# A change to a kernel

A Trainium2 kernel in raw Bass. Each change is traced through the code before it is run; then its result is given, and at the end why.

## The inputs

From the reference program:

~~~python
D_MODEL = 1024
BATCH = 1
SEQ = 2048
DEPTH = 1
N_META = 16
RWKV_WIDTH = D_MODEL // 2
HEAD_DIM = 64
RWKV_HEADS = RWKV_WIDTH // HEAD_DIM
W_LORA = 64
A_LORA = 64
G_LORA = 128
RWKV_PROJ = 3 * RWKV_WIDTH + W_LORA + A_LORA + G_LORA
RWKV_SPLITS = [RWKV_WIDTH, 2 * RWKV_WIDTH, 3 * RWKV_WIDTH, 3 * RWKV_WIDTH + W_LORA, 3 * RWKV_WIDTH + W_LORA + A_LORA]
GN_EPS = 64e-5
S5_WIDTH = D_MODEL // 2
S5_GROUP = 16
S5_GROUPS = S5_WIDTH // S5_GROUP
S5_STATE = 64
N_BRANCH = 2
PROJ_WIDTH = RWKV_PROJ + S5_WIDTH + N_BRANCH * D_MODEL
D_FF = 2816
CONV_W = 3
RMS_EPS = 1e-6
kernel_name = "rwkv7_s5_gated_hybrid_block"
~~~

The reference program's inputs, by name, type and shape:

~~~text
x: float32 [1, 2048, 1024]
meta_tokens: float32 [16, 1024]
norm_mix_pre: float32 [1, 1024]
norm_mix_post: float32 [1, 1024]
w_in: float32 [1, 1024, 4352]
rwkv_shift_mu: float32 [1, 1792]
rwkv_w0: float32 [1, 512]
rwkv_w_up: float32 [1, 64, 512]
rwkv_a0: float32 [1, 512]
rwkv_a_up: float32 [1, 64, 512]
rwkv_g_up: float32 [1, 128, 512]
rwkv_k_k: float32 [1, 512]
rwkv_k_a: float32 [1, 512]
rwkv_r_k: float32 [1, 8, 64]
rwkv_ln_gain: float32 [1, 512]
rwkv_ln_bias: float32 [1, 512]
rwkv_w_branch: float32 [1, 512, 1024]
s5_lambda_re: float32 [1, 32, 64]
s5_lambda_im: float32 [1, 32, 64]
s5_log_dt: float32 [1, 32]
s5_b_re: float32 [1, 32, 64, 16]
s5_b_im: float32 [1, 32, 64, 16]
s5_c_re: float32 [1, 32, 16, 64]
s5_c_im: float32 [1, 32, 16, 64]
s5_d: float32 [1, 512]
s5_w_glu: float32 [1, 512, 2048]
w_out: float32 [1, 1024, 1024]
norm_ffn_pre: float32 [1, 1024]
norm_ffn_post: float32 [1, 1024]
ffn_w_up: float32 [1, 1024, 5632]
ffn_conv_w: float32 [1, 3, 2816]
ffn_conv_b: float32 [1, 2816]
ffn_w_down: float32 [1, 2816, 1024]
~~~

## The kernel

This version passes the check below. Parts that the changes do not touch are left out, as marked.

~~~python
import math
from contextlib import ExitStack
import concourse.bass as bass
from concourse import mybir
F32 = mybir.dt.float32
F32R = mybir.dt.float32r
BF16 = mybir.dt.bfloat16
ALU = mybir.AluOpType
ACT = mybir.ActivationFunctionType
P = 128
D_MODEL, SEQ, N_META = 1024, 2048, 16
T = N_META + SEQ
KD = D_MODEL // P
SLOTS = 2
RMS_EPS, GN_EPS = 1e-6, 64e-5
RWKV_WIDTH, HEAD_DIM = D_MODEL // 2, 64
PAIRS = RWKV_WIDTH // P
RWKV_PROJ = 3 * RWKV_WIDTH + 256
CHUNK = 64
CHUNKS = -(-T // CHUNK)
ROLE_A, ROLE_B, ROLE_K, ROLE_R, ROLE_V = range(5)
S5_GROUPS, S5_GROUP, S5_STATE = 32, 16, 64
S5_CHUNK = P // S5_GROUP
# ... lines 24 to 30 stand in the diff
N_BLOCKS = 6
N_TOK = T // N_BLOCKS
COLUMNS = (("mu", M_RWKV), ("w0", PAIRS), ("a0", PAIRS), ("k_k", PAIRS), ("k_a", PAIRS), ("r_k", PAIRS), ("ln_g", PAIRS),
           ("ln_b", PAIRS), ("mix_pre", KD), ("ffn_pre", KD), ("conv_w", CONV_W * M_FF), ("conv_b", M_FF))
COL = {name: sum(n for _, n in COLUMNS[:j]) for j, (name, _) in enumerate(COLUMNS)}
N_COLS = sum(n for _, n in COLUMNS)
ROUNDER = 1.5 * 2.0 ** 23
def two_pi_parts():
    parts, rest = [], 2 * math.pi
    for bits in (8, 10):
        unit = 2.0 ** (math.floor(math.log2(rest)) - bits + 1)
        parts.append(math.floor(rest / unit) * unit)
        rest -= parts[-1]
    return parts + [rest]
TWO_PI_PARTS = two_pi_parts()
def norm_transpose(nc, name, sems, psum, src, x_hi, x_lo, gain, ident):
    rows_loaded, squares_done, std_ready, rstd_ready, rows_normed, turned, gained_ready, hi_ready, lo_ready, \
        eps_ready = sems(name, [("rows_loaded", 2), "squares_done", "std_ready", "rstd_ready", "rows_normed",
                                "turned", "gained_ready", "hi_ready", "lo_ready", "eps_ready"])
    with ExitStack() as ctx:
        sb = lambda n, shape, dt: ctx.enter_context(nc.sbuf_tensor(f"{name}_{n}", shape, dt))
        rows = sb("rows", [NT_ROWS, SLOTS, D_MODEL], F32)
        normed = sb("normed", [NT_ROWS, SLOTS, D_MODEL], F32)
        squares = sb("squares", [NT_ROWS, SLOTS, D_MODEL], BF16)
        stat = sb("stat", [NT_ROWS, SLOTS, 3], F32)
        eps = sb("eps", [NT_ROWS, 1], F32)
        gained = sb("gained", [P, SLOTS, KD, NT_ROWS], F32)
        block = ctx.enter_context(nc.Block())
        PAIRS_OF_TILES = T // NT_ROWS // SLOTS
        def turned_ps(u):
            return psum[:, 2 * u:2 * u + 2, 0:4 * NT_ROWS].rearrange("p b (k t) -> p b k t", k=4)
        LAST = PAIRS_OF_TILES - 1
# ... lines 63 to 74 left out
        def _(sp):
            with sp.Fori(0, PAIRS_OF_TILES) as i:
                for u in range(SLOTS):
                    sp.wait_ge(rows_normed, 2 * i + u + 1)
                    sp.dma_start(rows[:, u, :], src[bass.ds((2 * i + u) * NT_ROWS, NT_ROWS), :]).then_inc(rows_loaded[u], 16)
        @block.scalar
        def _(act):
            nc.scalar.preload_act_table(ACT.Sqrt)
            act.wait_ge(eps_ready, 1)
            def statistics(s, u, i):
                act.wait_ge(rows_loaded[u], 16 * i + 16)
                act.wait_ge(rows_normed, s + 1)
                nc.scalar.activation(squares[:, u, :], rows[:, u, :], ACT.Square, accum_out=stat[:, u, 0:1]).then_inc(squares_done, 1)
                act.wait_ge(squares_done, s + 1)
                nc.scalar.activation(stat[:, u, 1:2], stat[:, u, 0:1], ACT.Sqrt, scale=1.0 / D_MODEL, bias=eps[:]).then_inc(std_ready, 1)
            def split(s, u, i):
                act.wait_ge(gained_ready, s + 1 + SLOTS)
                nc.scalar.activation(x_hi[:, :, bass.ds(s * NT_ROWS, NT_ROWS)], gained[:, u], ACT.Copy).then_inc(hi_ready, 1)
            tiles(act, statistics, split)
        @block.vector
        def _(dve):
# ... lines 96 to 99 left out
            def norm(s, u, i):
# ... lines 101 to 103 left out
                dve.wait_ge(turned, s + 1)
                nc.vector.tensor_scalar(normed[:, u, :], rows[:, u, :], stat[:, u, 2:3], None, ALU.mult).then_inc(rows_normed, 1)
            def split(s, u, i):
                dve.wait_ge(turned, s + 1 + SLOTS)
                dve.wait_ge(lo_ready, s + 1)
                nc.vector.tensor_tensor(gained[:, u].rearrange("p (b k) t -> p b k t", b=2), turned_ps(u),
                                        gain.rearrange("p (b k) -> p b k", b=2).unsqueeze(3).broadcast_to([P, 2, 4, NT_ROWS]), ALU.mult).then_inc(gained_ready, 1)
                dve.wait_ge(hi_ready, s + 1)
                nc.vector.tensor_tensor(x_lo[:, :, bass.ds(s * NT_ROWS, NT_ROWS)], gained[:, u],
                                        x_hi[:, :, bass.ds(s * NT_ROWS, NT_ROWS)].bitcast(F32), ALU.subtract).then_inc(lo_ready, 1)
            tiles(dve, norm, split)
        @block.tensor
        def _(pe):
            pe.sem_inc(turned, SLOTS)
            with pe.Fori(0, PAIRS_OF_TILES) as i:
                for u in range(SLOTS):
                    pe.wait_ge(rows_normed, 2 * i + u + 1 + SLOTS)
                    pe.wait_ge(gained_ready, 2 * i + u + 1)
                    for k in range(KD):
# ... lines 123 to 132 stand in the diff
        w_hi = sb("w_hi", [P, SLOTS, KD, P], F32R)
        w_lo = sb("w_lo", [P, SLOTS, KD, P], F32R)
# ... lines 135 to 166 stand in the diff
                        store(2 * i - 2 + u, u)
            for u in range(SLOTS):
                store_gate(2 * LAST + u, u)
            for u in range(SLOTS):
                sp.wait_ge(stored[u], 16 * (M_RWKV + M_GATE) // 2 + 16)
# ... lines 172 to 178 stand in the diff
                    pe.wait_ge(evacuated, m * N_BLOCKS + n + 1)
                    cols = slice(n * N_TOK, (n + 1) * N_TOK)
                    for k in range(KD):
                        for w, x in ((w_hi, x_hi), (w_hi, x_lo), (w_lo, x_hi)):
                            mm = nc.tensor.matmul(psum[:, n, 0:N_TOK], w[:, u, k, :], x[:, k, cols],
                                                  start=(k == 0 and w is w_hi and x is x_hi), stop=(k == KD - 1 and w is w_lo))
                    mm.then_inc(products_done, 1)
            tile_loop(pe, tile)
        @block.scalar
        def _(act):
            act.sem_inc(evacuated, N_BLOCKS)
            act.wait_ge(pad_ready, 1)
            def split(m, i, u):
                if u == 0 and isinstance(i, int) and i > LAST:
                    return
                act.wait_ge(weight_loaded[u], 16 * i + 16)
# ... lines 195 to 209 stand in the diff
            tile_loop(act, tile)
        @block.vector
        def _(dve):
            nc.vector.memset(pre[:, :, 0:2], 0.0).then_inc(pad_ready, 1)
            dve.sem_inc(split_lo, SLOTS)
            dve.sem_inc(mixed_ready, SLOTS)
            def split(m, i, u):
                if u == 0 and isinstance(i, int) and i > LAST:
                    return
                dve.wait_ge(weight_loaded[u], 16 * i + 16)
# ... lines 220 to 322 stand in the diff
    def __call__(self, instruction):
        instruction.then_inc(self.sem, 1)
        self.n += 1
def s5_scan(nc, name, sems, psum, params, u_in, y_out, ident):
    G, H, C, N = S5_GROUPS, S5_GROUP, S5_CHUNK, S5_CHUNKS
    HG = G // 2
    J = C + 1
    names = ["params_loaded", "act_small", "small_ready", "u_loaded", "tables_built", "e_turned", "e_ready", "kernel_done",
             "kernel_ready", "toeplitz_loaded", "toeplitz_ready", "zeroed", "injected", "inject_used", "state_ready",
             "y_done", "y_ready", "y_turned", "y_flat", "stored", "dve_done", "factors_ready", "pool_done", "out_built"]
    (params_loaded, act_small, small_ready, u_loaded, tables_built, e_turned, e_ready, kernel_done,
     kernel_ready, toeplitz_loaded, toeplitz_ready, zeroed, injected, inject_used, state_ready,
     y_done, y_ready, y_turned, y_flat, stored, dve_done, factors_ready, pool_done, out_built) = sems(name, names)
    with ExitStack() as ctx:
        sb = lambda n, shape, dt=F32: ctx.enter_context(nc.sbuf_tensor(f"{name}_{n}", shape, dt))
# ... lines 338 to 373 left out
        block = ctx.enter_context(nc.Block())
# ... lines 375 to 380 left out
        def _(sp):
            for tile, key in ((lam_re, "lam_re"), (lam_im, "lam_im"), (log_dt, "log_dt"), (skip, "skip"),
                              (b_re, "b_re"), (b_im, "b_im"), (c_re, "c_re"), (c_im, "c_im")):
                sp.dma_start(tile[:], params[key]).then_inc(params_loaded, 16)
            for half in range(2):
                sp.wait_ge(y_done, half * HG)
                sp.dma_start(u[:], u_in[:, half * HG:(half + 1) * HG, :]).then_inc(u_loaded, 16)
                sp.wait_ge(kernel_ready, half + 1)
                sp.wait_ge(zeroed, 1)
                for tau in range(C):
                    sp.dma_start(toeplitz[tau * H:(tau + 1) * H, :, tau * H:], kernel_t[:, :, 0:P - tau * H]).then_inc(toeplitz_loaded, 16)
                for kt in range(2):
                    sp.wait_ge(y_flat, 6 * (2 * half + kt + 1))
                    sp.dma_start(y_out[2 * half + kt], y_cols[:, kt, :]).then_inc(stored, 16)
            sp.wait_ge(stored, 64)
        @block.gpsimd
        def _(pool):
# ... lines 398 to 400 left out
            for half in range(2):
# ... lines 402 to 412 left out
                nc.gpsimd.tensor_tensor(in_2[:], in_2[:], in_tmp[:], ALU.subtract).then_inc(tables_built, 1)
                pool.wait_ge(tables_built, half + 1)
        @block.scalar
        def _(act):
# ... lines 417 to 424 left out
            for half in range(2):
                for j in range(2):
                    act.wait_ge(e_turned, 2 * half + j + 1)
                    nc.scalar.activation(in_t[:, j].rearrange("p (b g) c -> p b (g c)", b=4), psum[:, 4 * j:4 * j + 4, :], ACT.Copy).then_inc(e_ready, 1)
# ... lines 429 to 434 left out
                for kt in range(2):
                    for ct in range(CT):
                        for th in range(2):
# ... lines 438 to 441 left out
                            first = ct * NT_ROWS * C + th * 4
                            dst = y_cols[:, kt, ct * NT_ROWS * C:(ct + 1) * NT_ROWS * C].rearrange("p (c a) -> p a c", a=C)[:, 4 * th:4 * th + 4, :]
                            nc.scalar.activation(dst, psum[:, 6 + e % 2, 0:4 * NT_ROWS].rearrange("p (a c) -> p a c", a=4), ACT.Copy).then_inc(y_flat, 1)
        @block.vector
        def _(dve):
# ... lines 447 to 556 left out
            for half in range(2):
# ... lines 558 to 593 left out
                for g in range(HG):
                    last = nc.vector.scalar_tensor_tensor(toeplitz[:, g, :], ident, skip[:, half * HG + g:half * HG + g + 1], toeplitz[:, g, :], ALU.mult, ALU.add)
# ... lines 596 to 673 left out
def rwkv_prepare(nc, name, sems, psum, proj, lora, cols, prep, bonus_out, gate_out, chunk_decay):
# ... lines 675 to 692 left out
    WIDE = SPAN[0]
    with ExitStack() as ctx:
        sb = lambda n, shape, dt=F32: ctx.enter_context(nc.sbuf_tensor(f"{name}_{n}", shape, dt))
# ... lines 696 to 698 left out
        sig, a, cs, cs_prev, kk, work, bonus, gate = (sb(n, [P, 2, WIDE]) for n in
# ... lines 700 to 705 left out
        block = ctx.enter_context(nc.Block())
        col = lambda key, j: cols[:, COL[key] + j:COL[key] + j + 1]
        def units(first=0, last=UNITS):
# ... lines 709 to 716 left out
        def _(sp):
            tokens = lambda h: slice(START[h], START[h] + SPAN[h])
            def load(s, j, h, n):
                if s >= RKV_SLOTS:
                    sp.wait_ge(bonus_ready, s - RKV_SLOTS + 1)
                sp.dma_start(rkv[:, s % RKV_SLOTS, :, 0:n], proj[j:3 * PAIRS:PAIRS, :, tokens(h)].rearrange("a p t -> p a t")).then_inc(loaded[s % RKV_SLOTS], 16)
# ... lines 723 to 878 left out
def rwkv_chunks(nc, name, sems, psum, prep, v_dram, chunk_decay, masks_dram, bonus_dram, gate_dram, cols, y_out, ident):
# ... lines 880 to 888 left out
    with ExitStack() as ctx:
        sb = lambda n, shape, dt=F32: ctx.enter_context(nc.sbuf_tensor(f"{name}_{n}", shape, dt))
# ... lines 891 to 909 left out
        block = ctx.enter_context(nc.Block())
# ... lines 911 to 932 left out
        def _(sp):
            sp.dma_start(masks[:], masks_dram).then_inc(masks_loaded, 16)
            def load(r, v, t0, n, sem):
                for h in range(2):
                    rows = slice(h * 64, (h + 1) * 64)
                    src = (prep[r] if r < 4 else v_dram)[:, rows, bass.ds(t0, n)]
                    sp.dma_start(roles[rows, v, r, :, h, S - n:S], src.rearrange("j p t -> p j t")).then_inc(sem[v], 16)
# ... lines 940 to 1198 left out
        def _(act):
# ... lines 1200 to 1216 left out
            def u_out(c):
# ... lines 1218 to 1220 left out
            def y_out_of(c):
                at(act, y_done, 1, c, 1)
                done(act, normed, 2, c)
                for h in range(2):
                    rows = slice(h * 64, (h + 1) * 64)
# ... lines 1226 to 1232 left out
            def y_flat_out(c):
                at(act, y_turned, 1, c, 2)
                for h in range(2):
                    rows = slice(h * 64, (h + 1) * 64)
# ... lines 1237 to 1275 left out
def branch_mix(nc, name, sems, psum, ya_dram, yb_dram, w_tiles, gates, mix_out):
    act_loaded, act_split_hi, act_split_lo, weight_loaded, split_hi, split_lo, products_done, sig_ready, mul_done, \
        za_used, mixed_ready, gates_loaded, stored = sems(name, [
            ("act_loaded", 2), "act_split_hi", "act_split_lo", "weight_loaded", "split_hi", "split_lo", "products_done",
            "sig_ready", "mul_done", "za_used", "mixed_ready", ("gates_loaded", 2), ("stored", 2)])
    with ExitStack() as ctx:
        sb = lambda n, shape, dt: ctx.enter_context(nc.sbuf_tensor(f"{name}_{n}", shape, dt))
        y_hi = sb("y_hi", [P, 2, K4, T], F32R)
        y_lo = sb("y_lo", [P, 2, K4, T], F32R)
        weight = sb("weight", [P, 3, K4, P], F32)
        w_hi = sb("w_hi", [P, SLOTS, 3, K4, P], F32R)
        w_lo = sb("w_lo", [P, SLOTS, 3, K4, P], F32R)
        sig = sb("sig", [P, SLOTS, N_TOK], F32)
        term = sb("term", [P, SLOTS, N_TOK], F32)
        gate = sb("gate", [P, 2, T], F32)
        mixed = sb("mixed", [P, SLOTS, T], F32)
        raw_a = sb("raw_a", [P, K4, N_TOK], F32)
        raw = (mixed[:, 1, 0:K4 * N_TOK].rearrange("p (k t) -> p k t", k=K4), raw_a[:])
        block = ctx.enter_context(nc.Block())
        LAST = KD // 2 - 1
        def tile_loop(eng, body, first=0):
            with eng.Fori(first, LAST) as i:
                for u in range(SLOTS):
                    body(2 * i + u, i, u)
            for u in range(SLOTS):
                body(2 * LAST + u, LAST, u)
# ... lines 1302 to 1304 left out
        def _(sp):
# ... lines 1306 to 1312 left out
            def load_gates(m, h):
                cols = slice(h * (T // 2), (h + 1) * (T // 2))
# ... lines 1315 to 1320 left out
            def store(m, u):
# ... lines 1322 to 1345 left out
        def _(pe):
            pe.sem_inc(products_done, SLOTS * 3 * N_BLOCKS)
            def tile(m, i, u):
                pe.wait_ge(split_hi, m + 1)
                pe.wait_ge(split_lo, m + 1)
                for n in range(N_BLOCKS):
                    for j in range(3):
# ... lines 1353 to 1361 left out
                        for k in range(K4):
                            src = 0 if part == 0 else 1
                            cols = slice(n * N_TOK, (n + 1) * N_TOK)
# ... lines 1365 to 1370 left out
        def _(act):
            act.sem_inc(sig_ready, SLOTS)
            def split(m, u):
                if isinstance(m, int) and m >= KD:
                    return
                act.wait_ge(weight_loaded, 16 * m + 16)
                act.wait_ge(products_done, (m + 1) * 3 * N_BLOCKS)
                nc.scalar.activation(w_hi[:, u], weight[:], ACT.Copy).then_inc(split_hi, 1)
# ... lines 1379 to 1384 left out
            def tile(m, i, u):
                split(m + 1, 1 - u)
                for n in range(N_BLOCKS):
                    if isinstance(m, int) and m == 0 and n + 1 < N_BLOCKS:
                        split_activations(n + 1)
                    act.wait_ge(products_done, ((m + SLOTS) * N_BLOCKS + n) * 3 + 1)
                    act.wait_ge(za_used, m * N_BLOCKS + n + 1)
                    nc.scalar.activation(sig[:, n % 2, :], psum[:, bank(n, 0), 0:N_TOK], ACT.Sigmoid).then_inc(sig_ready, 1)
# ... lines 1393 to 1396 left out
        def _(dve):
# ... lines 1398 to 1400 left out
            def split(m, u):
                if isinstance(m, int) and m >= KD:
                    return
                dve.wait_ge(split_hi, m + 1)
                nc.vector.tensor_tensor(w_lo[:, u], weight[:], w_hi[:, u].bitcast(F32), ALU.subtract).then_inc(split_lo, 1)
            split(0, 0)
            def split_activations(n):
                for b in range(2):
                    cols = slice(n * N_TOK, (n + 1) * N_TOK)
# ... lines 1410 to 1412 left out
            def tile(m, i, u):
                split(m + 1, 1 - u)
                dve.wait_ge(stored[u], 16 * i + 16)
                for n in range(N_BLOCKS):
                    cols = slice(n * N_TOK, (n + 1) * N_TOK)
# ... lines 1418 to 1433 left out
def token_projection(nc, name, sems, psum, acts, first_col, w_dram, k_tiles, passes, gain, residual, out, out_first, meta_tile, next_norm=None):
    TILES = SEQ // P
    LAST = TILES // 2 - 1
# ... lines 1437 to 1440 left out
        squares_done, std_ready, rstd_ready, scaled, finished, stored, gain_loaded, eps_ready = sems(name, [
            ("weight_loaded", RAW), "w_hi_done", "w_lo_done", "k_done", "acts_loaded", "acts_hi", "acts_lo",
            "evacuated", ("rows_loaded", 2), "summed", "squares_done", "std_ready", "rstd_ready", "scaled", "finished",
            ("stored", 2), "gain_loaded", "eps_ready"])
    row_squares_done, row_std_ready, row_rstd_ready, row_normed, turned, turned_out = sems(name + "_next", [
        "row_squares_done", "row_std_ready", "row_rstd_ready", "row_normed", "turned", "turned_out"])
    with ExitStack() as ctx:
        sb = lambda n, shape, dt: ctx.enter_context(nc.sbuf_tensor(f"{name}_{n}", shape, dt))
        w_hi = sb("w_hi", [P, k_tiles, D_MODEL], F32R)
        w_lo = sb("w_lo", [P, k_tiles, D_MODEL], F32R)
# ... lines 1451 to 1454 left out
        rows = sb("rows", [P, SLOTS, D_MODEL], F32)
# ... lines 1456 to 1460 left out
        if next_norm:
            next_x, next_gain, ident = next_norm
# ... lines 1463 to 1465 left out
        block = ctx.enter_context(nc.Block())
        def tiles(eng, ahead, body, part, first=0):
# ... lines 1468 to 1491 left out
        def _(sp):
# ... lines 1493 to 1501 left out
            def store(r, u, n, token):
# ... lines 1503 to 1539 left out
        def _(pe):
            pe.sem_inc(k_done, k_tiles)
            for part in range(passes):
                def products(s, r, u, i, n, token):
                    pe.wait_ge(acts_hi, s + 1)
                    pe.wait_ge(acts_lo, s + 2)
                    pe.wait_ge(evacuated, s + 1)
                    for k in range(k_tiles):
                        pe.wait_ge(w_lo_done, part * k_tiles + k + 1)
                        for h in range(2):
                            for a, w in ((a_hi, w_hi), (a_hi, w_lo), (a_lo, w_hi)):
                                mm = nc.tensor.matmul(psum[0:n, 2 * u + h, :], a[:, u, k, 0:n], w[:, k, h * HALF:(h + 1) * HALF],
                                                      start=(k == 0 and a is a_hi and w is w_hi), stop=(k == k_tiles - 1 and a is a_lo))
                        mm.then_inc(k_done, 1)
                def turn(s, r, u, i, n, token):
                    pe.wait_ge(row_normed, r + 1 + SLOTS)
                    pe.wait_ge(turned_out, r + 1)
                    for k in range(KD):
                        mm = nc.tensor.transpose(psum[:, 4 + 2 * u + k // 4, k % 4 * P:k % 4 * P + n], row_normed_buf[0:n, u, k * P:(k + 1) * P], ident[0:n, 0:n])
                    mm.then_inc(turned, 1)
# ... lines 1560 to 1566 left out
        def _(act):
# ... lines 1568 to 1571 left out
            for part in range(passes):
                def split(s, r, u, i, n, token):
                    act.wait_ge(acts_loaded, 16 * s + 16)
                    act.wait_ge(k_done, s * k_tiles if not isinstance(s, int) or s > 1 else k_tiles)
                    nc.scalar.activation(a_hi[:, u, :, 0:n], a_raw[:, :, 0:n], ACT.Copy).then_inc(acts_hi, 1)
# ... lines 1577 to 1609 left out
        def _(dve):
# ... lines 1611 to 1617 left out
            for part in range(passes):
                def split(s, r, u, i, n, token):
                    dve.wait_ge(acts_hi, s + 1)
                    nc.vector.tensor_tensor(a_lo[:, u, :, 0:n], a_raw[:, :, 0:n], a_hi[:, u, :, 0:n].bitcast(F32), ALU.subtract).then_inc(acts_lo, 1)
# ... lines 1622 to 1665 left out
def ffn_up(nc, name, sems, psum, x, x_hi, x_lo, w_tiles, conv_w, conv_b, hidden_out):
    weight_loaded, split_hi, split_lo, products_done, a_evacuated, conv_done, gelu_done, b_used, tap_done, stored = sems(name, [
        "weight_loaded", "split_hi", "split_lo", "products_done", "a_evacuated", "conv_done", "gelu_done", "b_used", "tap_done", ("stored", 2)])
    x_split_hi, x_split_lo = sems(name + "_x", ["x_split_hi", "x_split_lo"])
    with ExitStack() as ctx:
        sb = lambda n, shape, dt: ctx.enter_context(nc.sbuf_tensor(f"{name}_{n}", shape, dt))
        weight = sb("weight", [P, 2, KD, P], F32)
        w_hi = sb("w_hi", [P, SLOTS, 2, KD, P], F32R)
        w_lo = sb("w_lo", [P, SLOTS, 2, KD, P], F32R)
        a_pre = sb("a_pre", [P, T], F32)
        hidden = sb("hidden", [P, SLOTS, SEQ], F32)
        block = ctx.enter_context(nc.Block())
        GROUPS = 2 * N_BLOCKS
        LAST = M_FF // 2 - 1
        def tile_loop(eng, body):
            with eng.Fori(0, LAST) as i:
                for u in range(SLOTS):
                    body(2 * i + u, i, u)
            for u in range(SLOTS):
                body(2 * LAST + u, LAST, u)
# ... lines 1686 to 1689 left out
        def _(sp):
            def load(m):
                sp.wait_ge(split_lo, m + 1)
                sp.dma_start(weight[:], w_tiles[bass.ds(m, 1)].rearrange("o p a k c -> p (o a k) c")).then_inc(weight_loaded, 16)
            def store(m, u):
                sp.wait_ge(b_used, m * N_BLOCKS + 2 * N_BLOCKS)
                sp.dma_start(hidden_out[bass.ds(m, 1)].rearrange("o p t -> p (o t)"), hidden[:, u, :]).then_inc(stored[u], 16)
            for u in range(SLOTS):
                sp.sem_inc(stored[u], 16)
            for u in range(SLOTS):
                load(u)
            with sp.Fori(1, M_FF // 2) as i:
                for u in range(SLOTS):
                    load(2 * i + u)
                    store(2 * i - 2 + u, u)
            for u in range(SLOTS):
                store(2 * LAST + u, u)
            for u in range(SLOTS):
                sp.wait_ge(stored[u], 16 * M_FF // 2 + 16)
        @block.tensor
        def _(pe):
            pe.sem_inc(products_done, SLOTS * GROUPS)
            def tile(m, i, u):
                pe.wait_ge(split_hi, m + 1)
                pe.wait_ge(split_lo, m + 2)
                for part in range(2):
                    for n in range(N_BLOCKS):
# ... lines 1717 to 1731 left out
                        mm.then_inc(products_done, 1)
            tile_loop(pe, tile)
        @block.scalar
        def _(act):
            act.sem_inc(a_evacuated, N_BLOCKS)
            def split(m, i, u):
                if isinstance(i, int) and i > LAST:
                    return
                act.wait_ge(weight_loaded, 16 * m + 16)
                act.wait_ge(products_done, (m + 1) * GROUPS)
                nc.scalar.activation(w_hi[:, u], weight[:], ACT.Copy).then_inc(split_hi, 1)
            def split_x(n):
                nc.scalar.activation(x_hi[:, :, block_cols(n)], x[:, :, block_cols(n)], ACT.Copy).then_inc(x_split_hi, 1)
# ... lines 1745 to 1748 left out
            def tile(m, i, u):
                split(m + 1, i + u, 1 - u)
                act.wait_ge(conv_done, m + 1)
                for n in range(N_BLOCKS):
                    act.wait_ge(products_done, (m + SLOTS) * GROUPS + n + 1)
                    nc.scalar.activation(a_pre[:, n * N_TOK:(n + 1) * N_TOK], psum[:, bank(u, 0, n), 0:N_TOK], ACT.Copy).then_inc(a_evacuated, 1)
                act.wait_ge(conv_done, m + 2)
                nc.scalar.activation(hidden[:, u, :], hidden[:, u, :], ACT.Gelu_apprx_tanh).then_inc(gelu_done, 1)
            tile_loop(act, tile)
        @block.vector
        def _(dve):
            dve.sem_inc(split_lo, 1)
            dve.sem_inc(conv_done, 1)
            dve.sem_inc(b_used, N_BLOCKS)
            def split(m, i, u):
                if isinstance(i, int) and i > LAST:
                    return
                dve.wait_ge(split_hi, m + 1)
                nc.vector.tensor_tensor(w_lo[:, u], weight[:], w_hi[:, u].bitcast(F32), ALU.subtract).then_inc(split_lo, 1)
            def split_x(n):
                dve.wait_ge(x_split_hi, n + 1)
                nc.vector.tensor_tensor(x_lo[:, :, block_cols(n)], x[:, :, block_cols(n)], x_hi[:, :, block_cols(n)].bitcast(F32), ALU.subtract).then_inc(x_split_lo, 1)
# ... lines 1771 to 1774 left out
            def tile(m, i, u):
# ... lines 1776 to 1781 left out
                nc.vector.tensor_scalar(out, tap(2), weight_of(2), conv_b[:, bass.ds(m, 1)], ALU.mult, ALU.add).then_inc(tap_done, 1)
# ... lines 1783 to 1787 left out
                for n in range(N_BLOCKS):
                    skip = N_META if n == 0 else 0
                    cols = hidden[:, u, n * N_TOK - N_META + skip:(n + 1) * N_TOK - N_META]
                    dve.wait_ge(products_done, (m + SLOTS) * GROUPS + N_BLOCKS + n + 1)
                    nc.vector.tensor_tensor(cols, cols, psum[:, bank(u, 1, n), skip:N_TOK], ALU.mult).then_inc(b_used, 1)
            tile_loop(dve, tile)
def hybrid_block(nc, ins, out):
    dram = lambda name, shape: nc.dram_tensor("scratch_" + name, shape, F32).ap()
    rwkv_proj = dram("rwkv_proj", [M_RWKV, P, T])
    gates = dram("gates", [M_GATE, P, T])
    s5_u = dram("s5_u", [P, S5_GROUPS, S5_CHUNKS])
    roles = dram("roles", [4, PAIRS, P, T])
    bonus = dram("bonus", [PAIRS, P, T])
    rwkv_gate = dram("rwkv_gate", [PAIRS, P, T])
    rwkv_y = dram("rwkv_y", [K4, P, T])
    s5_y = dram("s5_y", [K4, P, T])
    mixed = dram("mixed", [KD, P, T])
    h1 = dram("h1", [T, D_MODEL])
    hidden = dram("hidden", [M_FF, P, SEQ])
    with ExitStack() as ctx:
        in_use = []
        def sems(prefix, names):
            def new(n):
                in_use.append(nc.alloc_semaphore(f"{prefix}_{n}"))
                return in_use[-1]
            return [new(n) if isinstance(n, str) else [new(f"{n[0]}{j}") for j in range(n[1])] for n in names]
# ... lines 1814 to 1817 left out
        psum = ctx.enter_context(nc.psum_tensor("psum", [P, 8, 512], F32))
        cols_t = ctx.enter_context(nc.sbuf_tensor("cols_sb", [P, N_COLS], F32))
        ident_t = ctx.enter_context(nc.sbuf_tensor("ident_sb", [P, P], F32))
        decay_t = ctx.enter_context(nc.sbuf_tensor("chunk_decay", [P, PAIRS, CHUNKS], F32))
        cols, ident, decay = cols_t[:], ident_t[:], decay_t[:]
        consts_loaded, = sems("main", ["consts_loaded"])
        with nc.Block() as block:
            @block.sync
            def _(sp):
                sp.dma_start(cols, ins["columns"]).then_inc(consts_loaded, 16)
                sp.dma_start(ident, ins["identity"]).then_inc(consts_loaded, 16)
                sp.wait_ge(consts_loaded, 32)
        def normed_part(name, stack):
            return stack.enter_context(nc.sbuf_tensor(name, [P, KD, T], F32R))
# ... lines 1832 to 1839 stand in the diff
        stage_ends()
        s5_scan(nc, "s5", sems, psum, ins, s5_u, s5_y, ident)
        branch_mix(nc, "mix", sems, psum, rwkv_y, s5_y, ins["w_mix_tiles"], gates, mixed)
        with ExitStack() as inner:
            h_normed = inner.enter_context(nc.sbuf_tensor("h_normed", [P, KD, T], F32))[:]
            token_projection(nc, "mixout", sems, psum, mixed, N_META, ins["w_out"], KD, 1, ins["mix_post"], ins["h0"], h1, N_META, True,
                             (h_normed, cols[:, COL["ffn_pre"]:COL["ffn_pre"] + KD], ident))
            stage_ends()
        with ExitStack() as inner:
            h_lo, h_hi = normed_part("h_lo", inner), normed_part("h_hi", inner)
            ffn_up(nc, "up", sems, psum, h_normed, h_hi, h_lo, ins["w_up_tiles"], cols[:, COL["conv_w"]:COL["conv_w"] + CONV_W * M_FF],
                   cols[:, COL["conv_b"]:COL["conv_b"] + M_FF], hidden)
        token_projection(nc, "down", sems, psum, hidden, 0, ins["w_down"], M_FF // 2, 2, ins["ffn_post"], h1, out, 0, False)
        stage_ends()
def lay_out(np, i):
    i = {name: np.asarray(a) for name, a in i.items()}
    one = {name: a[0] for name, a in i.items() if name != "meta_tokens"}
    channels = lambda a: a.reshape(-1, P).T
    def k_tiles(w, width):
        k, m = w.shape
        return w.reshape(k // P, P, m // width, width).transpose(2, 1, 0, 3)
    columns = {"mu": "rwkv_shift_mu", "w0": "rwkv_w0", "a0": "rwkv_a0", "k_k": "rwkv_k_k", "k_a": "rwkv_k_a", "r_k": "rwkv_r_k",
               "ln_g": "rwkv_ln_gain", "ln_b": "rwkv_ln_bias", "mix_pre": "norm_mix_pre", "ffn_pre": "norm_ffn_pre",
               "conv_w": "ffn_conv_w", "conv_b": "ffn_conv_b"}
    w_in = one["w_in"]
    s5_at = RWKV_PROJ
    gates_at = s5_at + D_MODEL // 2
    glu, up = one["s5_w_glu"], one["ffn_w_up"]
    twice = lambda a: np.concatenate([a, a], axis=0)
    rows = lambda a: np.broadcast_to(a[None], (P, *a.shape))
    index = np.arange(P)
    head, token = index // CHUNK, index % CHUNK
    same = head[:, None] == head[None, :]
    r, c = token[:, None], token[None, :]
    masks = [same & (r < c), same & (r <= c), same & (c == r + 1) & (r % 2 == 0)]
    masks += [same & (r // b % 2 == 1) & (c // b == r // b - 1) for b in (2, 4, 8, 16, 32)]
    arrays = {
        "h0": np.concatenate([i["meta_tokens"], one["x"]], axis=0),
# ... lines 1878 to 1885 stand in the diff
        "mix_post": rows(one["norm_mix_post"]),
        "w_up_tiles": np.stack([k_tiles(up[:, :D_FF], P), k_tiles(up[:, D_FF:], P)], axis=2),
        "w_down": one["ffn_w_down"].reshape(M_FF, P, D_MODEL),
        "ffn_post": rows(one["norm_ffn_post"]),
        "lam_re": twice(one["s5_lambda_re"].T),
        "lam_im": twice(one["s5_lambda_im"].T),
        "log_dt": rows(one["s5_log_dt"]),
        "skip": np.tile(one["s5_d"].reshape(S5_GROUPS, S5_GROUP).T, (S5_CHUNK, 1)),
        "b_re": twice(one["s5_b_re"].transpose(1, 0, 2)),
        "b_im": twice(one["s5_b_im"].transpose(1, 0, 2)),
        "c_re": twice(one["s5_c_re"].transpose(2, 0, 1)),
        "c_im": twice(one["s5_c_im"].transpose(2, 0, 1)),
    }
    return {name: np.ascontiguousarray(a) for name, a in arrays.items()}
def kernel(**inputs):
    import numpy as np
    import concourse.bacc as bacc
    from concourse.bass_utils import run_bass_kernel_spmd
    arrays = lay_out(np, inputs)
    nc = bacc.Bacc("TRN2", target_bir_lowering=False, num_devices=1)
    ins = {name: nc.dram_tensor(f"in_{name}", a.shape, F32, kind="ExternalInput").ap() for name, a in arrays.items()}
    out = nc.dram_tensor("out_h", [SEQ, D_MODEL], F32, kind="ExternalOutput").ap()
    hybrid_block(nc, ins, out)
    r = run_bass_kernel_spmd(nc, [{f"in_{name}": a for name, a in arrays.items()}], core_ids=[0])
    return r.results[0]["out_h"].reshape(1, SEQ, D_MODEL)
~~~

## The check

Each version is built for the chip and then run in the instruction-level simulator with its race detector on. The run must end, and the outputs must be finite and agree with the reference within bounds. A version can fail by a data race, a semaphore race, a deadlock, NaN or inf, wrong values, a read of memory that it has not written, or a refusal by the build. The simulator fills memory that was never written with NaN and refuses most reads of bytes that still belong to an earlier tile.

## Change 1, to the kernel above

~~~diff
--- before.py
+++ after.py
@@ -24,7 +24,7 @@
 S5_CHUNKS = T // S5_CHUNK
 CT = 3
 NT_ROWS = S5_CHUNKS // CT
-M_RWKV, M_GATE = RWKV_PROJ // P, 2 * D_MODEL // P
+M_RWKV, M_GATE, M_S5 = RWKV_PROJ // P, 2 * D_MODEL // P, D_MODEL // 2 // P
 D_FF, CONV_W = 2816, 3
 M_FF = D_FF // P
 K4 = RWKV_WIDTH // P
@@ -123,10 +123,10 @@
                         mm = nc.tensor.transpose(turned_ps(u)[:, k // 4, k % 4, :], normed[:, u, k * P:(k + 1) * P],
                                                  ident[0:NT_ROWS, 0:NT_ROWS])
                     mm.then_inc(turned, 1)
-def in_projection(nc, name, sems, psum, x_hi, x_lo, w_tiles, mu, rwkv_out, gate_out):
-    weight_loaded, split_hi, split_lo, products_done, evacuated, difference_ready, mixed_ready, stored, pad_ready = sems(name, [
+def in_projection(nc, name, sems, psum, x_hi, x_lo, w_tiles, mu, s5_out, rwkv_out, gate_out):
+    weight_loaded, split_hi, split_lo, products_done, evacuated, difference_ready, mixed_ready, stored, pad_ready, s5_stored = sems(name, [
         ("weight_loaded", 2), "split_hi", "split_lo", "products_done", "evacuated", "difference_ready", "mixed_ready",
-        ("stored", 2), "pad_ready"])
+        ("stored", 2), "pad_ready", ("s5_stored", 2)])
     with ExitStack() as ctx:
         sb = lambda n, shape, dt: ctx.enter_context(nc.sbuf_tensor(f"{name}_{n}", shape, dt))
         weight = sb("weight", [P, SLOTS, KD, P], F32)
@@ -135,32 +135,48 @@
         pre = sb("pre", [P, SLOTS, 2 + T], F32)
         mixed = sb("mixed", [P, SLOTS, T], F32)
         block = ctx.enter_context(nc.Block())
-        LAST = (M_RWKV + M_GATE) // 2 - 1
+        TILES = M_S5 + M_RWKV + M_GATE
+        LAST = TILES // 2 - 1
+        S5_END, RWKV_END = M_S5 // 2, (M_S5 + M_RWKV) // 2
+        N_CHUNKS = N_TOK // S5_CHUNK
         def tile_loop(eng, body):
-            with eng.Fori(0, M_RWKV // 2) as i:
+            for i in range(S5_END):
                 for u in range(SLOTS):
-                    body(2 * i + u, i, u, True)
-            with eng.Fori(M_RWKV // 2, LAST) as i:
+                    body(2 * i + u, i, u, "s5")
+            with eng.Fori(S5_END, RWKV_END) as i:
                 for u in range(SLOTS):
-                    body(2 * i + u, i, u, False)
+                    body(2 * i + u, i, u, "rwkv")
+            with eng.Fori(RWKV_END, LAST) as i:
+                for u in range(SLOTS):
+                    body(2 * i + u, i, u, "gate")
             for u in range(SLOTS):
-                body(2 * LAST + u, LAST, u, False)
+                body(2 * LAST + u, LAST, u, "gate")
         @block.sync
         def _(sp):
             def load(m, u):
                 sp.wait_ge(split_lo, m + 1)
                 sp.dma_start(weight[:, u], w_tiles[bass.ds(m, 1)].rearrange("o p k c -> p (o k) c")).then_inc(weight_loaded[u], 16)
+            def store_s5(m, u):
+                sp.wait_ge(evacuated, m * N_BLOCKS + 2 * N_BLOCKS)
+                groups = P // S5_GROUP
+                for a in range(S5_CHUNK):
+                    dst = s5_out[a * S5_GROUP:(a + 1) * S5_GROUP, m * groups:(m + 1) * groups, :].rearrange("h g c -> g h c")
+                    sp.dma_start(dst, mixed[:, u, a * S5_CHUNKS:(a + 1) * S5_CHUNKS]).then_inc(s5_stored[u], 16)
             def store_rwkv(m, u):
-                sp.wait_ge(mixed_ready, m + 1 + SLOTS)
-                sp.dma_start(rwkv_out[bass.ds(m, 1)].rearrange("o p t -> p (o t)"), mixed[:, u, :]).then_inc(stored[u], 16)
+                sp.wait_ge(mixed_ready, m + 1 + SLOTS - M_S5)
+                sp.dma_start(rwkv_out[bass.ds(m - M_S5, 1)].rearrange("o p t -> p (o t)"), mixed[:, u, :]).then_inc(stored[u], 16)
             def store_gate(m, u):
                 sp.wait_ge(evacuated, m * N_BLOCKS + 2 * N_BLOCKS)
-                sp.dma_start(gate_out[bass.ds(m - M_RWKV, 1)].rearrange("o p t -> p (o t)"), mixed[:, u, :]).then_inc(stored[u], 16)
+                sp.dma_start(gate_out[bass.ds(m - M_S5 - M_RWKV, 1)].rearrange("o p t -> p (o t)"), mixed[:, u, :]).then_inc(stored[u], 16)
             for u in range(SLOTS):
                 sp.sem_inc(stored[u], 16)
             for u in range(SLOTS):
                 load(u, u)
-            for first, last, store in ((1, M_RWKV // 2 + 1, store_rwkv), (M_RWKV // 2 + 1, LAST + 1, store_gate)):
+            for i in range(1, S5_END + 1):
+                for u in range(SLOTS):
+                    load(2 * i + u, u)
+                    store_s5(2 * i - 2 + u, u)
+            for first, last, store in ((S5_END + 1, RWKV_END + 1, store_rwkv), (RWKV_END + 1, LAST + 1, store_gate)):
                 with sp.Fori(first, last) as i:
                     for u in range(SLOTS):
                         load(2 * i + u, u)
@@ -172,7 +188,7 @@
         @block.tensor
         def _(pe):
             pe.sem_inc(products_done, SLOTS * N_BLOCKS)
-            def tile(m, i, u, rwkv):
+            def tile(m, i, u, kind):
                 pe.wait_ge(split_hi, m + 1)
                 pe.wait_ge(split_lo, m + 1 + SLOTS)
                 for n in range(N_BLOCKS):
@@ -195,15 +211,21 @@
                 act.wait_ge(products_done, (m + 1) * N_BLOCKS)
                 nc.scalar.activation(w_hi[:, u], weight[:, u], ACT.Copy).then_inc(split_hi, 1)
             split(0, 0, 0)
-            def tile(m, i, u, rwkv):
+            def tile(m, i, u, kind):
                 split(m + 1, i + u, 1 - u)
-                if rwkv:
-                    act.wait_ge(mixed_ready, m + 1)
+                if kind == "s5":
+                    if i:
+                        act.wait_ge(s5_stored[u], 16 * S5_CHUNK * i)
+                elif kind == "rwkv":
+                    act.wait_ge(mixed_ready, m + 1 - M_S5)
                 else:
-                    act.wait_ge(stored[u], 16 * i + 16)
+                    act.wait_ge(stored[u], 16 * (i - S5_END) + 16)
                 for n in range(N_BLOCKS):
                     act.wait_ge(products_done, (m + SLOTS) * N_BLOCKS + n + 1)
-                    if rwkv:
+                    if kind == "s5":
+                        by_place = mixed[:, u, :].rearrange("p (a c) -> p c a", a=S5_CHUNK)[:, n * N_CHUNKS:(n + 1) * N_CHUNKS, :]
+                        nc.scalar.activation(by_place, psum[:, n, 0:N_TOK].rearrange("p (c a) -> p c a", a=S5_CHUNK), ACT.Copy).then_inc(evacuated, 1)
+                    elif kind == "rwkv":
                         nc.scalar.activation(pre[:, u, 2 + n * N_TOK:2 + (n + 1) * N_TOK], psum[:, n, 0:N_TOK], ACT.Copy).then_inc(evacuated, 1)
                     else:
                         nc.scalar.activation(mixed[:, u, n * N_TOK:(n + 1) * N_TOK], psum[:, n, 0:N_TOK], ACT.Sigmoid).then_inc(evacuated, 1)
@@ -220,103 +242,19 @@
                 dve.wait_ge(split_hi, m + 1)
                 nc.vector.tensor_tensor(w_lo[:, u], weight[:, u], w_hi[:, u].bitcast(F32), ALU.subtract).then_inc(split_lo, 1)
             split(0, 0, 0)
-            def tile(m, i, u, rwkv):
+            def tile(m, i, u, kind):
                 split(m + 1, i + u, 1 - u)
-                if not rwkv:
+                if kind != "rwkv":
                     return
                 dve.wait_ge(evacuated, (m + 2) * N_BLOCKS)
-                dve.wait_ge(stored[u], 16 * i + 16)
+                if isinstance(i, int) and i == S5_END:
+                    dve.wait_ge(s5_stored[u], 16 * S5_CHUNK * S5_END)
+                dve.wait_ge(stored[u], 16 * (i - S5_END) + 16)
                 nc.vector.tensor_tensor(mixed[:, u, :], pre[:, u, 1:1 + T], pre[:, u, 2:2 + T], ALU.subtract).then_inc(difference_ready, 1)
-                dve.wait_ge(difference_ready, m + 1)
-                nc.vector.scalar_tensor_tensor(mixed[:, u, :], mixed[:, u, :], mu[:, bass.ds(m, 1)], pre[:, u, 2:2 + T],
+                dve.wait_ge(difference_ready, m + 1 - M_S5)
+                nc.vector.scalar_tensor_tensor(mixed[:, u, :], mixed[:, u, :], mu[:, bass.ds(m - M_S5, 1)], pre[:, u, 2:2 + T],
                                                ALU.mult, ALU.add).then_inc(mixed_ready, 1)
             tile_loop(dve, tile)
-def s5_inputs(nc, name, sems, psum, x_hi, x_lo, w_dram, u_out, ident):
-    HG = S5_GROUPS // 2
-    COLS = HG * S5_GROUP
-    weight_loaded, split_hi, split_lo, products_done, evacuated, turned, turned_out, stored = sems(name, [
-        "weight_loaded", "split_hi", "split_lo", "products_done", "evacuated", "turned", "turned_out", "stored"])
-    with ExitStack() as ctx:
-        sb = lambda n, shape, dt: ctx.enter_context(nc.sbuf_tensor(f"{name}_{n}", shape, dt))
-        weight = sb("weight", [P, KD, COLS], F32)
-        w_hi = sb("w_hi", [P, 2, KD, COLS], F32R)
-        w_lo = sb("w_lo", [P, 2, KD, COLS], F32R)
-        rows = sb("rows", [NT_ROWS, SLOTS, HG, S5_CHUNK, S5_GROUP], F32)
-        cols = sb("cols", [P, HG, NT_ROWS], F32)
-        block = ctx.enter_context(nc.Block())
-        @block.sync
-        def _(sp):
-            sp.sem_inc(stored, 16)
-            for half in range(2):
-                sp.wait_ge(split_lo, half + 1)
-                sp.dma_start(weight[:], w_dram[half]).then_inc(weight_loaded, 16)
-            for half in range(2):
-                for ct in range(CT):
-                    sp.wait_ge(turned_out, half * CT + (ct + 2))
-                    sp.dma_start(u_out[:, half * HG:(half + 1) * HG, ct * NT_ROWS:(ct + 1) * NT_ROWS], cols[:]).then_inc(stored, 16)
-            sp.wait_ge(stored, 16 * 2 * CT + 16)
-        @block.tensor
-        def _(pe):
-            pe.sem_inc(products_done, 1)
-            pe.sem_inc(turned, 1)
-            for half in range(2):
-                def products(ct):
-                    for tau in range(S5_CHUNK):
-                        pe.wait_ge(evacuated, half * (CT * S5_CHUNK) + (ct * S5_CHUNK + tau + 1))
-                        first = ct * NT_ROWS * S5_CHUNK + tau
-                        for k in range(KD):
-                            for x, w in ((x_hi, w_hi), (x_hi, w_lo), (x_lo, w_hi)):
-                                mm = nc.tensor.matmul(psum[0:NT_ROWS, tau % 4, 0:COLS], x[:, k, first:first + (NT_ROWS - 1) * S5_CHUNK + 1:S5_CHUNK], w[:, half, k, :],
-                                                      start=(k == 0 and x is x_hi and w is w_hi), stop=(k == KD - 1 and x is x_lo))
-                        mm.then_inc(products_done, 1)
-                def turn(ct):
-                    pe.wait_ge(evacuated, half * (CT * S5_CHUNK) + ((ct + 1) * S5_CHUNK + 4))
-                    pe.wait_ge(turned_out, half * CT + (ct + 1))
-                    for g in range(HG):
-                        mm = nc.tensor.transpose(psum[:, 4 + g // 4, (g % 4) * NT_ROWS:(g % 4 + 1) * NT_ROWS],
-                                                 rows[:, ct % 2, g].rearrange("c t h -> c (t h)"), ident[0:NT_ROWS, 0:NT_ROWS])
-                    mm.then_inc(turned, 1)
-                pe.wait_ge(split_hi, half + 1)
-                pe.wait_ge(split_lo, half + 2)
-                products(0)
-                for ct in range(1, CT):
-                    products(ct)
-                    turn(ct - 1)
-                turn(CT - 1)
-        @block.scalar
-        def _(act):
-            act.sem_inc(evacuated, 4)
-            def split(half):
-                act.wait_ge(weight_loaded, 16 * half + 16)
-                nc.scalar.activation(w_hi[:, half], weight[:], ACT.Copy).then_inc(split_hi, 1)
-            split(0)
-            for half in range(2):
-                for ct in range(CT):
-                    if half == 0 and ct == 1:
-                        split(1)
-                    if ct >= 2:
-                        act.wait_ge(turned, half * CT + ct)
-                    else:
-                        act.wait_ge(turned, half * CT + 1)
-                    for tau in range(S5_CHUNK):
-                        act.wait_ge(products_done, half * (CT * S5_CHUNK) + (ct * S5_CHUNK + tau + 2))
-                        nc.scalar.activation(rows[:, ct % 2, :, tau, :], psum[0:NT_ROWS, tau % 4, 0:COLS].rearrange("c (g h) -> c g h", h=S5_GROUP),
-                                             ACT.Copy).then_inc(evacuated, 1)
-        @block.vector
-        def _(dve):
-            dve.sem_inc(split_lo, 1)
-            dve.sem_inc(turned_out, 1)
-            def split(half):
-                dve.wait_ge(split_hi, half + 1)
-                nc.vector.tensor_tensor(w_lo[:, half], weight[:], w_hi[:, half].bitcast(F32), ALU.subtract).then_inc(split_lo, 1)
-            split(0)
-            for half in range(2):
-                for ct in range(CT):
-                    if half == 0 and ct == 1:
-                        split(1)
-                    dve.wait_ge(turned, half * CT + (ct + 2))
-                    dve.wait_ge(stored, half * (16 * CT) + (16 * ct + 16))
-                    nc.vector.tensor_copy(cols[:].rearrange("p (b g) c -> p b (g c)", b=4), psum[:, 4:8, 0:4 * NT_ROWS]).then_inc(turned_out, 1)
 class Count:
     def __init__(self, sem):
         self.sem, self.n = sem, 0
@@ -1832,8 +1770,7 @@
         with ExitStack() as inner:
             x_hi, x_lo = normed_part("x_hi", inner), normed_part("x_lo", inner)
             norm_transpose(nc, "pre", sems, psum, ins["h0"], x_hi, x_lo, cols[:, COL["mix_pre"]:COL["mix_pre"] + KD], ident)
-            in_projection(nc, "proj", sems, psum, x_hi, x_lo, ins["w_in_tiles"], cols[:, COL["mu"]:COL["mu"] + M_RWKV], rwkv_proj, gates)
-            s5_inputs(nc, "s5in", sems, psum, x_hi, x_lo, ins["w_in_s5"], s5_u, ident)
+            in_projection(nc, "proj", sems, psum, x_hi, x_lo, ins["w_in_tiles"], cols[:, COL["mu"]:COL["mu"] + M_RWKV], s5_u, rwkv_proj, gates)
         stage_ends()
         rwkv_prepare(nc, "prep", sems, psum, rwkv_proj, ins["lora"], cols, roles, bonus, rwkv_gate, decay)
         rwkv_chunks(nc, "chunk", sems, psum, roles, rwkv_proj[2 * PAIRS:3 * PAIRS], decay, ins["chunk_masks"], bonus, rwkv_gate, cols, rwkv_y, ident)
@@ -1878,8 +1815,7 @@
         "columns": np.concatenate([channels(one[columns[name]]) for name, _ in COLUMNS], axis=1),
         "identity": np.eye(P, dtype=np.float32),
         "chunk_masks": np.stack(masks, axis=1).astype(np.float32),
-        "w_in_tiles": np.concatenate([k_tiles(w_in[:, :s5_at], P), k_tiles(w_in[:, gates_at:], P)], axis=0),
-        "w_in_s5": k_tiles(w_in[:, s5_at:gates_at], S5_GROUPS * S5_GROUP // 2),
+        "w_in_tiles": np.concatenate([k_tiles(w, P) for w in (w_in[:, s5_at:gates_at], w_in[:, :s5_at], w_in[:, gates_at:])], axis=0),
         "lora": np.stack([np.concatenate([one["rwkv_w_up"], one["rwkv_a_up"]], axis=0), one["rwkv_g_up"]], axis=1),
         "w_mix_tiles": np.stack([k_tiles(w, P) for w in (one["rwkv_w_branch"], glu[:, :D_MODEL], glu[:, D_MODEL:])], axis=2),
         "w_out": one["w_out"].reshape(KD, P, D_MODEL),
~~~

### Trace

1. Hunks in order.
 - Constants: `M_S5 = D_MODEL // 2 // P` = 4; M_RWKV = 14 and M_GATE = 16.
 - `in_projection` signature: new `s5_out`, new semaphores `s5_stored[0..1]`.
 - Loops: TILES = 34, LAST = 16, S5_END = 2, RWKV_END = 9, N_CHUNKS = 344 // 8 = 43. `tile_loop` has an unrolled part and two `Fori` loops. The sync queue gains `store_s5` and shifted `store_rwkv`, `store_gate`.
 - Tensor: a renamed argument only.
 - Scalar: an "s5" evacuation from `psum[:, n, 0:344]` into permuted `mixed[:, u]`, and shifted waits.
 - Vector: shifted waits on `mixed`, `difference_ready` and `mu`, plus a guarded wait on `s5_stored`. `s5_inputs` is removed.
 - Call site and `w_in_tiles`: order s5, rwkv, gate; `w_in_s5` is removed.

2. Tile counts. Unrolled i = 0, 1 gives m = 0..3. `Fori(2, 9)` gives m = 4..17, 14 tiles. `Fori(9, 16)` gives m = 18..31, and the tail gives 32 and 33, 16 gate tiles. The weight concatenation is 4 + 14 + 16 tiles in that order. Indices `m - M_S5` (0..13) and `m - M_S5 - M_RWKV` (0..15) fit their tensors.

3. Loads on the sync queue: 0, 1; then i = 1: 2, 3; i = 2: 4, 5; `Fori(3, 10)`: 6..19; `Fori(10, 17)`: 20..33. Each tile is loaded once. Do the stores match? i = 1 stores s5 tiles 0, 1; i = 2 stores 2, 3; the next loop stores 4..17, the next 18..31, the tail 32, 33. `load(4)` waits `split_lo` 5, that is the initial 2 plus tiles 0, 1, 2. This does not need a later store, so no cycle appears there.

4. Weight split in the unrolled part. `split(m + 1, i + u, 1 - u)` at m = 0 is `split(1, 0, 1)`, and at m = 1 is `split(2, 1, 0)`, waiting `weight_loaded[0]` 32, which loads 0 and 2 give. Its `products_done` wait is 18 = 12 initial + 6 of tile 0, so slot 0 of `w_hi` is free. At m = 33 the call is `split(34, 17, 0)`, which returns because 17 > LAST. Closed.

5. Data layout of the s5 store. `by_place` views `mixed[:, u]` as (a c) with place a*258 + c; block n covers chunks 43n..43n+42. PSUM column c*8 + a is token 344n + 8c + a, so chunk 43n + c, offset a. The two operands are both [128, 43, 8]. Block 5 ends at chunk 258. The store sends partition p, for which group = m*8 + p // 16 and h = p % 16, into `s5_out[a*16 + h, m*8 + g, :]`, which is the (tau, h) partition order the removed `"c (t h)"` transpose produced. The values agree.

6. The shapes of that DMA are [8, 16, 258] in DRAM against [128, 258] in SBUF. The element count and order agree: 8*16 = 128. The SBUF side keeps its partitions in dim 0 and steps nothing else across partitions. Whether the builder accepts 8*16 in DRAM against the 128 partitions is not decided by the printed lines; it stays a small risk of refusal.

7. Reuse of `mixed` among s5 tiles. Tile 2 (i = 1, u = 0) is written by the scalar engine after `act.wait_ge(s5_stored[u], 16 * S5_CHUNK * i)` = 128. Only tile 0's eight DMAs, 8*16 = 128, can be there, since `store_s5(2)` waits `evacuated` 24, which needs tile 2 evacuated. 128 is therefore the full count and not a mixture. Closed.

8. Reuse of `mixed` from s5 to rwkv. Tiles 2 and 3 are read out of slots 0 and 1 by sixteen DMAs. The next writer is the vector engine at m = 4 and 5: `nc.vector.tensor_tensor(mixed[:, u, :], pre[...], ..., ALU.subtract)`. Which wait covers these reads? The intended one is `if isinstance(i, int) and i == S5_END: dve.wait_ge(s5_stored[u], 16 * S5_CHUNK * S5_END)`, value 256. But m = 4 runs inside `with eng.Fori(S5_END, RWKV_END) as i`. Is `i` a Python integer there? `Fori` traces its body once for seven trips and `bass.ds(m, 1)` takes the runtime value; the guard in `split` likewise tests `isinstance(i, int)` to tell the peeled tail from the loop. So `i` is a loop value, the test is False, and the wait is never emitted. The only integer trips of `tile_loop` are "s5" and "gate", which return before this line.

9. Could another wait cover it?
 - `dve.wait_ge(stored[u], 16 * (i - S5_END) + 16)` is 16 at i = 2, met by the initial `sem_inc(stored[u], 16)`.
 - `dve.wait_ge(evacuated, (m + 2) * N_BLOCKS)` is 36 at m = 4: it orders the scalar engine's writes, and `store_s5(2)` is released at 24, but its completion does not feed `evacuated`.
 - The scalar wait at m = 4 is `mixed_ready` 1, met by the initial 2. Its last `s5_stored` wait was 128, at tile 3.
 - Weight loads: `load(4)` is issued before `store_s5(2)`. `load(5)` is issued after it, and the vector engine does depend on load 5 through `split(5)`. The Trainium skill's DMA page states that completion is not FIFO per issuing engine and that only the full semaphore count says that a DMA has landed. A later load's semaphore does not vouch for the eight stores.
 No line closes the read of `mixed[:, 0]` by `store_s5(2)` against the write at m = 4, nor slot 1 for tile 3 against m = 5.

10. End of the block. The sync queue's last wait is `stored[u]` >= 16*30//2 + 16 = 256, that is 16 + 15*16. It leaves out `s5_stored`, so the last s5 writes to `s5_u` are not waited for there by their own semaphore either. `stage_ends` is left out. Whether this is a second weak point, in DRAM and later than the first, is not decided here.

11. Remaining counts. rwkv m = 4: `difference_ready` 1, `store_rwkv` waits `mixed_ready` 3 = 2 + 1. m = 6: scalar waits `mixed_ready` 3, so tile 4 has released `pre[:, 0]`. Gate at i = 9 waits `stored[u]` 128 = 16 + 7*16. All close. The new activation reads PSUM and writes SBUF fp32, legal for the scalar engine. The removed block took its own semaphores and buffers with it; `s5_u` is now written by `store_s5`.

12. Weighing. The counts, indices and layout hold. The wait that should protect `mixed` at the change from s5 to rwkv is guarded by a test that is False inside `Fori`, so DMA reads of tiles 2 and 3 and vector writes of tiles 4 and 5 touch the same SBUF bytes with nothing between them on any schedule. In practice the DMAs may well finish in time, so values could be right, but the race detector judges order. That fault is met before the unwaited `s5_u` writes. A build refusal over the unequal DMA ranks is the lesser alternative. The forecast is a data race on `mixed`.

Verdict before the run: it fails with a data race (chance of passing: 4 in 100).

### Result

The version failed with a semaphore race.

~~~text
SemaphoreRace: Pool (I-2479) clears semaphore 123:proj_s5_stored0 from 256 to 0 but is not ordered after these increments of it, which may then land after it:
  SP (I-338) (incremented it to 144)
  SP (I-339) (incremented it to 160)
  SP (I-340) (incremented it to 176)
  SP (I-341) (incremented it to 192)
  SP (I-342) (incremented it to 208)
  SP (I-343) (incremented it to 224)
  SP (I-344) (incremented it to 240)
  SP (I-345) (incremented it to 256)
~~~

## Trying a fix

Steps 8 to 10 found it: the test on `i == S5_END` is False inside `Fori`, so `s5_stored[u]` never gets its wait for 256. Increments 144 to 256 of `proj_s5_stored0` stay unordered before Pool's clear; slot 1 has the same gap. Waiting in the vector body also protects `mixed`.

~~~diff
--- before.py
+++ after.py
@@ -248,6 +248,5 @@
                     return
                 dve.wait_ge(evacuated, (m + 2) * N_BLOCKS)
-                if isinstance(i, int) and i == S5_END:
-                    dve.wait_ge(s5_stored[u], 16 * S5_CHUNK * S5_END)
+                dve.wait_ge(s5_stored[u], 16 * S5_CHUNK * S5_END)
                 dve.wait_ge(stored[u], 16 * (i - S5_END) + 16)
                 nc.vector.tensor_tensor(mixed[:, u, :], pre[:, u, 1:1 + T], pre[:, u, 2:2 + T], ALU.subtract).then_inc(difference_ready, 1)
~~~

Each slot receives two tiles of eight DMAs, 256 in all, so the wait is exact and holds on every later trip. Tiles 2 and 3 are evacuated and stored without needing a vector write of tile 4 or 5, so no cycle forms. The wait covers `mixed`, `s5_u` and the clear of both semaphores. A second fault in the left-out `stage_ends` or in the s5 values is the remaining risk, and it looks small. Chance of passing: 90 in 100.

The patched version passed the check.

The pass confirms that the emitted waits order the clear after every counted increment; it was not run on a chip. The patch cures the fault; the vector writes of tiles 4 and 5 now also wait until the last s5 stores have completed. For the reads of `mixed` the wait is a second guard: loads 5 and 6 already ordered those reads before the writes.

## Why change 1 failed

The message gives the rule: a clear must be ordered after every earlier increment of its semaphore, which may otherwise land after it. Before the change, `s5_inputs` ended on `sp.wait_ge(stored, 16 * 2 * CT + 16)`.

Chip harm is unclear. The Trainium skill's DMA page lands a semaphore increment after its engine's earlier writes, and later 128-partition transfers, which are waited for, use all 16 engines; yet sharing a queue is no substitute for the transfer's own semaphore.

The trace in hindsight. Step 8 found the dead guard, but the forecast followed the wrong consequence. Step 10 noted that the last sync wait "leaves out `s5_stored`" and applied this only to the bytes of `s5_u`. It never asked what happens to a semaphore whose final value nobody waits for. `in_use` collects every semaphore in `sems`, which hints at a later clear.

Step 9's "No line closes the read" went too far. On the vector queue `split(5)` runs before tile 4's write, and `split(6)` before tile 5's. They depend on loads 5 and 6, issued after the stores of tiles 2 and 3. Within one ring a later packet's write comes after an earlier packet's read, and these loads have 128 as the outermost count on both sides, hence all 16 engines. The step used only the warning about completion. Step 12's "nothing between them on any schedule" falls with it.

The patched version waits for all s5 stores of both slots on the vector queue, so the missing wait on `s5_stored` that step 10 noted is closed there too.

To carry over. When a change adds a DMA semaphore, check that some emitted wait reaches its final value before the block's semaphores are cleared. A wait guarded by `isinstance(i, int)` inside a `Fori` body that is traced once for several trips is not emitted.
